# A change to a kernel

A Trainium2 kernel in Tile for eight cores. Each change is traced through the code before it is run; then its result is given, and at the end why.

## The inputs

From the reference program:

~~~python
D_MODEL = 1024
BATCH = 1
SEQ = 512
DEPTH = 2
EXPAND = 2
BRANCH = EXPAND * D_MODEL
N_HEADS = 16
QK_HALF = 64
V_DIM = 2 * QK_HALF
QK_WIDTH = N_HEADS * 2 * QK_HALF
N_MIXERS = 2
CHUNK = 128
SGU_GROUPS = 16
SGU_GROUP_DIM = BRANCH // SGU_GROUPS
N_BUCKETS = 32
MAX_DISTANCE = 128
Q_BLOCK = 128
EPS = 1e-6
N_ATTN = (DEPTH + 1) // 2
N_SGU = DEPTH // 2
kernel_name = "hybrid_diffattn_chunked_sgu"
_drawn_inputs = setup_float32
def setup_float32(seed: int = 0) -> dict:
    key = jax.random.key(0)
    ks = jax.random.split(key, 17)
    f32 = jnp.float32
    n = lambda k, shape, s: jax.random.normal(k, shape, f32) * s
    return {
        "x": n(ks[0], (BATCH, SEQ, D_MODEL), 1.0),
        "rel_bias": n(ks[1], (N_BUCKETS, N_HEADS), 0.5),
        "attn_norm": 1.0 + n(ks[2], (N_ATTN, D_MODEL), 0.02),
        "attn_w_in": n(ks[3], (N_ATTN, D_MODEL, 2 * QK_WIDTH + 2 * BRANCH), D_MODEL ** -0.5),
        "attn_lam_q1": n(ks[4], (N_ATTN, QK_HALF), 0.1),
        "attn_lam_k1": n(ks[5], (N_ATTN, QK_HALF), 0.1),
        "attn_lam_q2": n(ks[6], (N_ATTN, QK_HALF), 0.1),
        "attn_lam_k2": n(ks[7], (N_ATTN, QK_HALF), 0.1),
        "attn_subln": 1.0 + n(ks[8], (N_ATTN, V_DIM), 0.02),
        "attn_w_out": n(ks[9], (N_ATTN, BRANCH, D_MODEL), BRANCH ** -0.5),
        "sgu_norm": 1.0 + n(ks[10], (N_SGU, D_MODEL), 0.02),
        "sgu_w_in": n(ks[11], (N_SGU, D_MODEL, 3 * BRANCH), D_MODEL ** -0.5),
        "sgu_v_norm": 1.0 + n(ks[12], (N_SGU, BRANCH), 0.02),
        "sgu_w_s": n(ks[13], (N_SGU, SGU_GROUPS, CHUNK, CHUNK), CHUNK ** -0.5),
        "sgu_b_s": 1.0 + n(ks[14], (N_SGU, SGU_GROUPS, CHUNK), 0.02),
        "sgu_w_out": n(ks[15], (N_SGU, BRANCH, D_MODEL), BRANCH ** -0.5),
        "final_norm": 1.0 + n(ks[16], (D_MODEL,), 0.02),
    }
def setup_float32(seed=0):
    import zlib
    import numpy as np
    out = dict(_drawn_inputs(seed))
    spreads = {}
    factors = {'attn_lam_k1': 3.421,
     'attn_lam_q2': 3.625,
     'attn_subln': 5.257,
     'sgu_norm': 3.438,
     'sgu_v_norm': 8.0,
     'sgu_b_s': 6.214,
     'final_norm': 2.856}
    for name, (base, spread) in spreads.items():
        noise = np.random.default_rng([zlib.crc32(name.encode()), seed]).standard_normal(out[name].shape)
        drawn = base * np.exp(spread * noise) if base else spread * noise
        out[name] = __import__('jax').numpy.asarray(drawn.astype(out[name].dtype))
    for name, factor in factors.items():
        out[name] = (out[name] * factor).astype(out[name].dtype)
    return out
def setup_inputs():
    return {k: jnp.asarray(v).astype(jnp.bfloat16) for k, v in setup_float32(0).items()}
~~~

## The kernel

This version passes the check below. Lines that stand in the diff are not repeated here, as marked.

~~~python
import math
import numpy as np
import concourse.bass as bass
from concourse import mybir
AF = mybir.ActivationFunctionType
OP = mybir.AluOpType
AX = mybir.AxisListType
BF = mybir.dt.bfloat16
F32 = mybir.dt.float32
CORE = ("core_a", "core_b", "hbm")
ALL = [list(range(8))]
EPS = 1e-6
def input_shard_spec():
    return {
        "rel_bias": (None, CORE),
        "sgu_v_norm": (None, CORE),
        "sgu_w_s": (None, CORE, None, None),
        "sgu_b_s": (None, CORE, None),
    }
def _bucket(n):
    if n < 16:
        return n
    big = 16 + int(np.float32(np.log(np.float32(n) / np.float32(16))) / np.float32(math.log(8.0)) * np.float32(16))
    return min(big, 31)
def kernel(tc, ins, outs):
    nc = tc.nc
    V, S, G, T, SP = nc.vector, nc.scalar, nc.gpsimd, nc.tensor, nc.sync
    import ml_dtypes
    cst = np.zeros((128, 512), np.float32)
    cst[:, 0:128] = np.eye(128)
    cst[:, 128:256] = np.eye(128)[::-1]
    cst[:, 256:384] = np.triu(np.ones((128, 128)))
    cst[:, 384:512] = 1.0
    oh = np.zeros((33, 640), np.float32)
    for j in range(640):
        n = 511 - j
        if n >= 0:
            oh[_bucket(n), j] = 1.0
        else:
            oh[32, j] = 1.0
    cst_d = nc.inline_tensor(cst.astype(ml_dtypes.bfloat16), name="cst_tab")
    oh_d = nc.inline_tensor(oh.astype(ml_dtypes.bfloat16), name="oh_tab")
    rb_d = nc.dram_tensor("rb_scratch", [2, 640], BF)
    with tc.sbuf_pool(name="sb", bufs=1) as sb, tc.sbuf_pool(name="wk", bufs=3) as wk, \
         tc.psum_pool(name="psA", bufs=3) as psA, tc.psum_pool(name="psB", bufs=2) as psB, \
         tc.psum_pool(name="psC", bufs=2) as psC, tc.psum_pool(name="psD", bufs=1) as psD:
        def t(name, shape, dt=BF):
            return sb.tile(shape, dt, name=name)
        yA = [t(f"yA{h}", [128, 8, 64]) for h in range(2)]
        hA = [t(f"hA{i}", [128, 4, 8, 64]) for i in range(2)]
        vss = t("vss", [128, 8, 4], F32)
        zA = [t(f"zA{h}", [128, 8, 64]) for h in range(2)]
        fin_all = t("fin_all", [64, 8, 1024])
        shared = [*yA, *hA, vss, *zA, fin_all]
        with tc.collective(replica_groups=ALL, shared_outs=[s[:] for s in shared], sems=8) as cc:
            sem = iter(cc.sems)
            def a2a(dst, src):
                s = next(sem)
                inc = cc.remote_dma_broadcast_einops(dst[:], src, remote_sem=s, rearrange="R p (S f) -> S p R f")
                cc.wait_inc(s, inc, acquire=[dst[:]])
            def ag(dst, src, pat="R p f -> S p R f"):
# ... lines 62 to 151 stand in the diff
            V.tensor_reduce(ls[:], lp[:], AX.X, OP.add)
            le = t("le", [1, 2], F32)
            S.activation(le[:], ls[:], AF.Exp)
            nl1 = t("nl1", [1, 1], F32)
            lam_init = 0.8 - 0.6 * math.exp(0.0)
            V.tensor_tensor(nl1[:], le[:, 1:2], le[:, 0:1], OP.subtract)
# ... lines 158 to 180 stand in the diff
                    for k in range(8):
                        T.matmul(pj[:, (s - 2) * 256:(s - 1) * 256], hT[:, k, b * 128:(b + 1) * 128], w[:, s, k, :],
                                 start=(k == 0), stop=(k == 7))
                V.tensor_copy(vs[:, b, :], pj[:, 0:256])
                th = wk.tile([128, 256], F32, name="th")
                S.activation(th[:], pj[:, 256:512], AF.Tanh, scale=0.5)
                V.scalar_tensor_tensor(sg[:, b, :], th[:], 1.0, pj[:, 256:512], OP.add, OP.mult)
            nm = t("nm", [128, 2, 4, 2], F32)
            ll = t("ll", [128, 2, 4, 2], F32)
# ... lines 190 to 195 stand in the diff
                Ps[h, i] = P
                for f in range(2):
                    sp = psA.tile([128, 512], F32, name="sp", tag="A")
                    lo, hi = 64 * f, 64 * f + 64
                    T.matmul(sp[:, 0:n], Jm, Gb[:, h, 512 - n:512], start=True, stop=False)
# ... lines 201 to 214 stand in the diff
                    T.matmul(pt[:, j * 128:(j + 1) * 128], P[:, 1, j * 128:(j + 1) * 128], dg[:], start=False, stop=True)
                aT = wk.tile([128, 512], BF, name="aT")
                if i % 2 == 0:
# ... lines 218 to 308 stand in the diff
                T.transpose(wtp[:, g * 128:(g + 1) * 128], wsr[:, g, :], ident)
                V.tensor_tensor(wT[:, g, :], wtp[:, g * 128:(g + 1) * 128], triT, OP.mult)
            bB = t("bB", [128, 256])
            bp = psB.tile([128, 256], F32, name="bp", tag="B")
            T.matmul(bp[:], ones[0:1, :], bsr[:], start=True, stop=True)
            V.tensor_scalar(bB[:], bp[:], 0.5, None, OP.mult)
            gv = t("gv", [128, 2], F32)
# ... lines 316 to 324 stand in the diff
                        T.matmul(acc[:, o * 64:(o + 1) * 64], wt[:, r, h, o * 128:(o + 1) * 128], act[:, r, :],
                                 start=(r == 0), stop=(r == 7))
            xTf = xT[:].rearrange("p k f -> p (k f)")
            acc0 = psA.tile([128, 512], F32, name="acc0", tag="A")
            outproj(acc0, wo, yA[0], 0)
            x1p = wk.tile([128, 512], F32, name="x1p", tag="th2")
            V.tensor_tensor(x1p[:], acc0[:], xTf, OP.add)
# ... lines 332 to 350 stand in the diff
                                r1f[:].unsqueeze(1).broadcast_to([128, 4, 64]), OP.mult)
# ... lines 352 to 375 stand in the diff
                gp = psB.tile([128, 512], F32, name="gp", tag="B")
                for k in range(8):
                    T.matmul(gp[:], w2[:, 2, k, g * 128:(g + 1) * 128], hsl(k, 0, 8), start=(k == 0), stop=(k == 7))
                th = wk.tile([128, 512], F32, name="th2")
                S.activation(th[:], gp[:], AF.Tanh, scale=0.5)
                m = wk.tile([128, 512], BF, name="mm")
                V.scalar_tensor_tensor(m[:], th[:], 1.0, gp[:], OP.add, OP.mult)
                up = psB.tile([128, 512], F32, name="up", tag="B")
                for k in range(8):
                    T.matmul(up[:], w2[:, 0, k, g * 128:(g + 1) * 128], hsl(k, 0, 8), start=(k == 0), stop=(k == 7))
                V.tensor_tensor(m2[g][:], up[:], m[:], OP.mult)
# ... lines 387 to 393 stand in the diff
                                           bB[:, g * 128:(g + 1) * 128], OP.mult, OP.add)
                return yb
            def zout(g, yb):
                V.tensor_tensor(zT[g][:], yb[:].rearrange("p b f -> p (b f)"), m2[g][:], OP.mult)
                a2a(zA[g], zT[g][:])
            gate_u(0)
            y0 = mix(0)
            zout(0, y0)
            y1 = mix(1)
            gate_u(1)
            zout(1, y1)
            acc2 = psA.tile([128, 512], F32, name="acc2", tag="A")
            outproj(acc2, wp, zA[0], 0)
            x2p = wk.tile([128, 512], F32, name="x2p", tag="th2")
            V.tensor_tensor(x2p[:], acc2[:], x1[:], OP.add)
            acc3 = psA.tile([128, 512], F32, name="acc3", tag="A")
            outproj(acc3, wp, zA[1], 1)
            x2 = wk.tile([128, 512], F32, name="x2", tag="th2")
            V.tensor_tensor(x2[:], acc3[:], x2p[:], OP.add)
            sq2 = wk.tile([128, 512], BF, name="sq2", tag="mm")
            S.activation(sq2[:], x2[:], AF.Square)
# ... lines 415 to 431 stand in the diff
~~~

## The check

Each version is built for the chip and then run in the instruction-level simulator with its race detector on. The run must end, and the outputs must be finite and agree with the reference within bounds. A version can fail by a data race, a semaphore race, a deadlock, NaN or inf, wrong values, a read of memory that it has not written, or a refusal by the build. The simulator fills memory that was never written with NaN and refuses most reads of bytes that still belong to an earlier tile. Tile gives a tile its slot at its first write; tiles of one tag take their slots in the order in which the code first writes them, while other ready work may be reordered; a deadlock over slots is found when the kernel is built.

## Change 1, to the kernel above

~~~diff
--- before.py
+++ after.py
@@ -62,90 +62,103 @@
                 s = next(sem)
                 inc = cc.remote_dma_broadcast_einops(dst[:], src, remote_sem=s, repeat=pat)
                 cc.wait_inc(s, inc, acquire=[dst[:]])
+            pid = SP.partition_id()
+            ms_ = tc.manual_schedule(engines={mybir.EngineType.PE})
+            ms_.__enter__()
             jkt = t("jkt", [128, 1024])
-            pid = SP.partition_id()
             xs = t("xs", [128, 4, 1024])
             for i in range(4):
                 S.dma_start(out=xs[:, i, :], in_=ins["x"][0, i * 128:(i + 1) * 128, :])
-            C = t("C", [128, 512])
-            SP.dma_start(out=C[:], in_=cst_d[:])
-            ident, Jm, triT, ones = C[:, 0:128], C[:, 128:256], C[:, 256:384], C[:, 384:512]
-            grow = t("grow", [27, 128])
-            SP.dma_start(out=grow[0:8, :], in_=ins["attn_norm"][0].rearrange("(k p) -> k p", p=128))
-            wi = ins["attn_w_in"][0].rearrange("(k p) (s c) -> p k s c", p=128, c=256)
-            w = t("w", [128, 4, 8, 256])
-            for s in range(2):
-                SP.dma_start(out=w[:, s, :, :], in_=wi[:, :, bass.ds(pid + 8 * s, 1), :])
-            SP.dma_start(out=grow[8:16, :], in_=ins["sgu_norm"][0].rearrange("(k p) -> k p", p=128))
-            SP.dma_start(out=grow[16:24, :], in_=ins["final_norm"].rearrange("(k p) -> k p", p=128))
-            SP.dma_start(out=grow[24:25, :], in_=ins["attn_subln"][:, :])
-            SP.dma_start(out=grow[25:27, :], in_=ins["sgu_v_norm"][0].rearrange("(k p) -> k p", p=128))
+            C = t("C", [128, 384])
+            SP.dma_start(out=C[:], in_=cst_d[:, 0:384])
+            ident, Jm, triT = C[:, 0:128], C[:, 128:256], C[:, 256:384]
             ohs = t("ohs", [33, 640])
             SP.dma_start(out=ohs[:], in_=oh_d[:])
             tab = t("tab", [33, 2])
             V.memset(tab[32:33, :], -1e30)
             SP.dma_start(out=tab[0:32, :], in_=ins["rel_bias"][:, :])
+            grow = t("grow", [27, 128])
+            G.dma_start(out=grow[0:8, :], in_=ins["attn_norm"][0].rearrange("(k p) -> k p", p=128))
+            wi = ins["attn_w_in"][0].rearrange("(k p) (s c) -> p k s c", p=128, c=256)
+            w = t("w", [128, 4, 8, 256])
+            def load_w(s, a, b):
+                return SP.dma_start(out=w[:, s, a:b, :], in_=wi[:, a:b, bass.ds(pid + 8 * s, 1), :])
+            load_w(0, 0, 4)
+            load_w(0, 4, 8)
+            load_w(1, 0, 8)
+            ones = t("ones", [128, 128])
+            G.memset(ones[:], 1.0)
+            rsb = t("rsb", [2, 640])
+            for a, b in ((0, 512), (512, 640)):
+                rp = psB.tile([128, 512], F32, name="rp", tag="B")
+                T.matmul(rp[0:2, 0:b - a], tab[:, :], ohs[:, a:b], start=True, stop=True)
+                V.tensor_copy(rsb[:, a:b], rp[0:2, 0:b - a])
+            load_w(2, 0, 8)
+            load_w(3, 0, 8)
+            SP.dma_start(out=rb_d[:, :], in_=rsb[:])
+            Gb = t("Gb", [128, 2, 512])
+            SP.dma_start(out=Gb[:], in_=bass.AP(rb_d, 0, [[1, 128], [640, 2], [1, 512]]))
             lv = t("lv", [1, 4, 64])
-            for i, nm in enumerate(["attn_lam_q1", "attn_lam_q2", "attn_lam_k1", "attn_lam_k2"]):
-                SP.dma_start(out=lv[:, i, :], in_=ins[nm][:, :])
+            for i, nm_ in enumerate(["attn_lam_q1", "attn_lam_q2", "attn_lam_k1", "attn_lam_k2"]):
+                G.dma_start(out=lv[:, i, :], in_=ins[nm_][:, :])
+            G.dma_start(out=grow[8:16, :], in_=ins["sgu_norm"][0].rearrange("(k p) -> k p", p=128))
+            G.dma_start(out=grow[16:24, :], in_=ins["final_norm"].rearrange("(k p) -> k p", p=128))
+            G.dma_start(out=grow[24:25, :], in_=ins["attn_subln"][:, :])
+            G.dma_start(out=grow[25:27, :], in_=ins["sgu_v_norm"][0].rearrange("(k p) -> k p", p=128))
             xm = t("xm", [64, 1024])
-            for s in range(2, 4):
-                SP.dma_start(out=w[:, s, :, :], in_=wi[:, :, bass.ds(pid + 8 * s, 1), :])
             SP.dma_start(out=xm[:], in_=ins["x"][0].rearrange("(r p) d -> p r d", p=64)[:, bass.ds(pid, 1), :])
-            wsr = t("wsr", [128, 2, 128])
-            SP.dma_start(out=wsr[:], in_=ins["sgu_w_s"][0].rearrange("g t s -> t g s"))
-            bsr = t("bsr", [1, 256])
-            SP.dma_start(out=bsr[:], in_=ins["sgu_b_s"][:, :, :].rearrange("o g t -> o (g t)"))
             wo = t("wo", [128, 8, 2, 1024])
             wod = ins["attn_w_out"][0].rearrange("(r h p) d -> p r h d", p=128, h=2)
             for h in range(2):
                 for q in range(2):
                     SP.dma_start(out=wo[:, q * 4:q * 4 + 4, h, :], in_=wod[:, q * 4:q * 4 + 4, h, :])
+            wsr = t("wsr", [128, 2, 128])
+            SP.dma_start(out=wsr[:], in_=ins["sgu_w_s"][0].rearrange("g t s -> t g s"))
+            bsr = t("bsr", [1, 256])
+            SP.dma_start(out=bsr[:], in_=ins["sgu_b_s"][:, :, :].rearrange("o g t -> o (g t)"))
             si = ins["sgu_w_in"][0].rearrange("(k p) (s c) -> p k s c", p=128, c=256)
             w2 = t("w2", [128, 3, 8, 256])
             for s in (1, 2, 0):
                 SP.dma_start(out=w2[:, s, :, :], in_=si[:, :, bass.ds(pid + 8 * s, 1), :])
             wp = t("wp", [128, 8, 2, 1024])
             wpd = ins["sgu_w_out"][0].rearrange("(r h p) d -> p r h d", p=128, h=2)
-            for h in range(2):
-                for q in range(4):
-                    SP.dma_start(out=wp[:, q * 2:q * 2 + 2, h, :], in_=wpd[:, q * 2:q * 2 + 2, h, :])
-            mhalf = t("mhalf", [128, 64], F32)
-            G.memset(mhalf[:], -0.5)
-            def rsq(out, in_):
-                n = in_.shape[-1]
-                G.tensor_tensor(out, in_, mhalf[0:in_.shape[0], 0:n], OP.pow)
-            ss = t("ss", [128, 4], F32)
-            rs = t("rs", [128, 4], F32)
-            xn = t("xn", [128, 4, 1024])
-            hT = t("hT", [128, 8, 512])
-            for i in range(4):
-                jk = jkt
-                S.activation(jk[:, :], xs[:, i, :], AF.Square, accum_out=ss[:, i:i + 1])
-                ms = wk.tile([128, 1], F32, name="ms")
-                V.tensor_scalar(ms[:], ss[:, i:i + 1], 1.0 / 1024, EPS, OP.mult, OP.add)
-                rsq(rs[:, i:i + 1], ms[:])
-                V.tensor_scalar(xn[:, i, :], xs[:, i, :], rs[:, i:i + 1], None, OP.mult)
-            gps = psB.tile([128, 27], BF, name="gps", tag="B")
+            I32 = mybir.dt.int32
+            def newton(out, x, shape, tag):
+                y = wk.tile(shape, F32, name="nwy", tag=tag + "y")
+                a = wk.tile(shape, F32, name="nwa", tag=tag + "a")
+                V.tensor_scalar(y[:].bitcast(I32), x.bitcast(I32), -0.5, float(0x5f3759df), OP.mult, OP.add)
+                for it in range(2):
+                    V.scalar_tensor_tensor(a[:], y[:], -0.5, y[:], OP.mult, OP.mult)
+                    V.tensor_tensor(a[:], a[:], x, OP.mult)
+                    V.scalar_tensor_tensor(out if it == 1 else y[:], a[:], 1.5, y[:], OP.add, OP.mult)
+            def warm(n, cols=128):
+                for _ in range(n):
+                    wt_ = psD.tile([128, 512], F32, name="warm", tag="D")
+                    T.matmul(wt_[:, 0:cols], warmt[:, 0:128], warmt[:, 0:cols], start=True, stop=True)
+            warmt = t("warmt", [128, 512])
+            V.memset(warmt[:], 0.0)
+            warm(24)
+            gps = psB.tile([128, 8], BF, name="gps", tag="B")
             T.transpose(gps[:, 0:8], grow[0:8, :], ident[0:8, 0:8])
             gc = t("gc", [128, 27], F32)
             V.tensor_copy(gc[:, 0:8], gps[:, 0:8])
-            for k in range(8):
-                tp = psB.tile([128, 512], BF, name="tp", tag="B")
-                for i in range(4):
-                    T.transpose(tp[:, i * 128:(i + 1) * 128], xn[:, i, k * 128:(k + 1) * 128], ident)
-                if k % 2 == 0:
-                    V.tensor_scalar(hT[:, k, :], tp[:], gc[:, k:k + 1], None, OP.mult)
-                else:
-                    S.activation(hT[:, k, :], tp[:], AF.Copy, scale=gc[:, k:k + 1])
-            rsb = t("rsb", [2, 640])
-            for a, b in ((0, 512), (512, 640)):
-                rp = psB.tile([128, 512], F32, name="rp", tag="B")
-                T.matmul(rp[0:2, 0:b - a], tab[:, :], ohs[:, a:b], start=True, stop=True)
-                V.tensor_copy(rsb[:, a:b], rp[0:2, 0:b - a])
-            SP.dma_start(out=rb_d[:, :], in_=rsb[:])
-            Gb = t("Gb", [128, 2, 512])
-            SP.dma_start(out=Gb[:], in_=bass.AP(rb_d, 0, [[1, 128], [640, 2], [1, 512]]))
+            ss = t("ss", [128, 4], F32)
+            rs = t("rs", [128, 4], F32)
+            hT = t("hT", [128, 8, 512])
+            for i in range(4):
+                S.activation(jkt[:, :], xs[:, i, :], AF.Square, accum_out=ss[:, i:i + 1])
+                ms = wk.tile([128, 1], F32, name="ms")
+                V.tensor_scalar(ms[:], ss[:, i:i + 1], 1.0 / 1024, EPS, OP.mult, OP.add)
+                newton(rs[:, i:i + 1], ms[:], [128, 1], "n1")
+                xn = wk.tile([128, 1024], BF, name="xn", bufs=2)
+                V.tensor_scalar(xn[:], xs[:, i, :], rs[:, i:i + 1], None, OP.mult)
+                tp = psC.tile([128, 8, 128], BF, name="tp", tag="C")
+                for k in range(8):
+                    T.transpose(tp[:, k, :], xn[:, k * 128:(k + 1) * 128], ident)
+                V.tensor_tensor(hT[:, 0:6, i * 128:(i + 1) * 128], tp[:, 0:6, :],
+                                gc[:, 0:6].unsqueeze(2).broadcast_to([128, 6, 128]), OP.mult)
+                for k in (6, 7):
+                    S.activation(hT[:, k, i * 128:(i + 1) * 128], tp[:, k, :], AF.Copy, scale=gc[:, k:k + 1])
             lp = t("lp", [1, 2, 64], F32)
             V.tensor_tensor(lp[:], lv[:, 0:2, :], lv[:, 2:4, :], OP.mult)
             ls = t("ls", [1, 2], F32)
@@ -158,23 +171,20 @@
             V.tensor_scalar(nl1[:], nl1[:], -lam_init, None, OP.add)
             onef = t("onef", [1, 128], F32)
             V.memset(onef[:], 1.0)
-            nlp = psB.tile([128, 1], F32, name="nlp", tag="B")
-            T.matmul(nlp[:], onef[:], nl1[:], start=True, stop=True)
             nlam = t("nlam", [128, 1], F32)
-            V.tensor_copy(nlam[:], nlp[:])
             qT = [t(f"qT{h}", [128, 512]) for h in range(2)]
             kT = [t(f"kT{h}", [128, 512]) for h in range(2)]
             vs = t("vs", [128, 4, 256])
             sg = t("sg", [128, 4, 256])
-            def proj_qk(h):
-                for s, dst in ((0, qT[h]), (1, kT[h])):
-                    pj = psB.tile([128, 512], F32, name="pj", tag="B")
-                    for k in range(8):
-                        T.matmul(pj[:], w[:, s, k, h * 128:(h + 1) * 128], hT[:, k, :], start=(k == 0), stop=(k == 7))
-                    if s == 0:
-                        S.activation(dst[:], pj[:], AF.Copy, scale=0.125)
-                    else:
-                        V.tensor_copy(dst[:], pj[:])
+            def proj(s, h):
+                dst = (qT, kT)[s][h]
+                pj = psB.tile([128, 512], F32, name="pj", tag="B")
+                for k in range(8):
+                    T.matmul(pj[:], w[:, s, k, h * 128:(h + 1) * 128], hT[:, k, :], start=(k == 0), stop=(k == 7))
+                if s == 0:
+                    S.activation(dst[:], pj[:], AF.Copy, scale=0.125)
+                else:
+                    V.tensor_copy(dst[:], pj[:])
             def proj_vg(b):
                 pj = psB.tile([128, 512], F32, name="pj", tag="B")
                 for s in (2, 3):
@@ -190,6 +200,7 @@
             rl = t("rl", [128, 2, 4, 2], F32)
             cf = t("cf", [128, 2, 4], F32)
             Ps = {}
+            dgs = {}
             def scores(h, i):
                 n = (i + 1) * 128
                 P = wk.tile([128, 2, 512], BF, name="P")
@@ -201,14 +212,19 @@
                     T.matmul(sp[:, 0:n], qT[h][lo:hi, i * 128:(i + 1) * 128], kT[h][lo:hi, 0:n], start=False, stop=True)
                     V.tensor_reduce(nm[:, h, i, f:f + 1], sp[:, 0:n], AX.X, OP.max, negate=True)
                     S.activation(P[:, f, 0:n], sp[:, 0:n], AF.Exp, bias=nm[:, h, i, f:f + 1], accum_out=ll[:, h, i, f:f + 1])
-            ops = {}
-            def attnv(h, i):
-                n = (i + 1) * 128
-                P = Ps[h, i]
                 V.reciprocal(rl[:, h, i, :], ll[:, h, i, :])
                 V.scalar_tensor_tensor(cf[:, h, i:i + 1], ll[:, h, i, 0:1], nlam[:], rl[:, h, i, 1:2], OP.mult, OP.mult)
                 dg = wk.tile([128, 128], BF, name="dg")
                 V.tensor_scalar(dg[:], ident, cf[:, h, i:i + 1], None, OP.mult)
+                dgs[h, i] = dg
+            ops = {}
+            oss = t("oss", [128, 2, 4], F32)
+            orr = t("orr", [128, 2, 4], F32)
+            yT = [t(f"yT{h}", [128, 512]) for h in range(2)]
+            aTs = {}
+            def probT(h, i):
+                n = (i + 1) * 128
+                P, dg = Ps[h, i], dgs[h, i]
                 pt = psC.tile([128, 512], F32, name="pt", tag="C")
                 for j in range(i + 1):
                     T.matmul(pt[:, j * 128:(j + 1) * 128], P[:, 0, j * 128:(j + 1) * 128], ident, start=True, stop=False)
@@ -218,91 +234,81 @@
                     V.tensor_copy(aT[:, 0:n], pt[:, 0:n])
                 else:
                     S.activation(aT[:, 0:n], pt[:, 0:n], AF.Copy)
-                if i == 0:
+                aTs[h, i] = aT
+            def av(h, i):
+                if h not in ops:
                     ops[h] = psD.tile([128, 512], F32, name="ops", tag="D")
-                o = ops[h]
+                o, aT = ops[h], aTs[h, i]
                 for j in range(i + 1):
                     T.matmul(o[:, i * 128:(i + 1) * 128], aT[:, j * 128:(j + 1) * 128], vs[:, j, h * 128:(h + 1) * 128],
                              start=(j == 0), stop=(j == i))
-            oss = t("oss", [128, 2, 4], F32)
-            orr = t("orr", [128, 2, 4], F32)
-            yT = [t(f"yT{h}", [128, 512]) for h in range(2)]
-            def finish_head(h):
-                o = ops[h]
-                for i in range(4):
-                    jk = jkt[:, 0:128]
-                    S.activation(jk[:, :], o[:, i * 128:(i + 1) * 128], AF.Square, accum_out=oss[:, h, i:i + 1])
-                r1 = rl[:, h, :, 0]
-                tm = wk.tile([128, 4], F32, name="tm")
-                V.tensor_tensor(tm[:], oss[:, h, :], r1, OP.mult)
+                S.activation(jkt[:, 0:128], o[:, i * 128:(i + 1) * 128], AF.Square, accum_out=oss[:, h, i:i + 1])
+            def stats(h, a, b):
+                r1 = rl[:, h, a:b, 0]
+                tm = wk.tile([128, b - a], F32, name="tm", tag=f"tm{b - a}")
+                V.tensor_tensor(tm[:], oss[:, h, a:b], r1, OP.mult)
                 V.tensor_tensor(tm[:], tm[:], r1, OP.mult)
                 V.tensor_scalar(tm[:], tm[:], 1.0 / 128, EPS, OP.mult, OP.add)
-                tp = wk.tile([128, 4], F32, name="tpw")
-                rsq(tp[:], tm[:])
-                V.tensor_tensor(orr[:, h, :], tp[:], r1, OP.mult)
-                yp = psC.tile([128, 512], BF, name="yp", tag="C")
-                for i in range(4):
-                    y = wk.tile([128, 128], BF, name="y")
-                    V.scalar_tensor_tensor(y[:], o[:, i * 128:(i + 1) * 128], orr[:, h, i:i + 1],
-                                           sg[:, i, h * 128:(h + 1) * 128], OP.mult, OP.mult)
-                    T.transpose(yp[:, i * 128:(i + 1) * 128], y[:], ident)
-                V.tensor_scalar(yT[h][:], yp[:], gc[:, 24:25], 0.5 * (1.0 - lam_init), OP.mult, OP.mult)
+                tq = wk.tile([128, b - a], F32, name="tq", tag=f"tq{b - a}")
+                newton(tq[:], tm[:], [128, b - a], f"n{b - a}")
+                V.tensor_tensor(orr[:, h, a:b], tq[:], r1, OP.mult)
+            yps = {}
+            def yout(h, i):
+                if h not in yps:
+                    yps[h] = psC.tile([128, 512], BF, name="yp", tag="C")
+                y = wk.tile([128, 128], BF, name="y")
+                V.scalar_tensor_tensor(y[:], ops[h][:, i * 128:(i + 1) * 128], orr[:, h, i:i + 1],
+                                       sg[:, i, h * 128:(h + 1) * 128], OP.mult, OP.mult)
+                T.transpose(yps[h][:, i * 128:(i + 1) * 128], y[:], ident)
+            def ysend(h):
+                V.tensor_scalar(yT[h][:], yps[h][:], gc[:, 24:25], 0.5 * (1.0 - lam_init), OP.mult, OP.mult)
                 a2a(yA[h], yT[h][:])
-            proj_qk(0)
+            proj(0, 0)
+            proj(1, 0)
+            nlp = psB.tile([128, 1], F32, name="nlp", tag="B")
+            T.matmul(nlp[:], onef[:], nl1[:], start=True, stop=True)
+            V.tensor_copy(nlam[:], nlp[:])
+            scores(0, 3)
+            proj(0, 1)
+            scores(0, 2)
+            proj(1, 1)
+            scores(0, 1)
+            proj_vg(0)
             scores(0, 0)
-            proj_vg(0)
-            scores(0, 1)
+            probT(0, 3)
             proj_vg(1)
-            attnv(0, 0)
-            scores(0, 2)
+            probT(0, 2)
+            scores(1, 3)
             proj_vg(2)
-            attnv(0, 1)
-            scores(0, 3)
+            probT(0, 1)
+            scores(1, 2)
             proj_vg(3)
-            attnv(0, 2)
-            proj_qk(1)
-            attnv(0, 3)
-            scores(1, 3)
-            finish_gains = psB.tile([128, 27], BF, name="gps2", tag="B")
-            T.transpose(finish_gains[:], grow[:], ident[0:27, 0:27])
-            V.tensor_copy(gc[:, 8:27], finish_gains[:, 8:27])
-            finish_head(0)
-            scores(1, 2)
-            attnv_order = [3, 2, 1, 0]
+            probT(0, 0)
+            for i in (3, 2, 1, 0):
+                av(0, i)
+            scores(1, 1)
+            probT(1, 3)
+            gp2 = psB.tile([128, 27], BF, name="gps2", tag="B")
+            T.transpose(gp2[:], grow[:], ident[0:27, 0:27])
+            V.tensor_copy(gc[:, 8:27], gp2[:, 8:27])
+            scores(1, 0)
+            stats(0, 0, 4)
+            probT(1, 2)
+            for i in range(4):
+                yout(0, i)
+            ysend(0)
+            av(1, 3)
+            probT(1, 1)
+            av(1, 2)
+            probT(1, 0)
+            av(1, 1)
+            av(1, 0)
+            stats(1, 0, 4)
             xT = t("xT", [128, 8, 64])
             xp = psB.tile([128, 512], BF, name="xp", tag="B")
             for k in range(8):
                 T.transpose(xp[:, k * 64:(k + 1) * 64], xm[:, k * 128:(k + 1) * 128], ident[0:64, 0:64])
             V.tensor_copy(xT[:].rearrange("p k f -> p (k f)"), xp[:])
-            ops[1] = None
-            o1 = psD.tile([128, 512], F32, name="ops", tag="D")
-            ops[1] = o1
-            def attnv1(i):
-                n = (i + 1) * 128
-                P = Ps[1, i]
-                V.reciprocal(rl[:, 1, i, :], ll[:, 1, i, :])
-                V.scalar_tensor_tensor(cf[:, 1, i:i + 1], ll[:, 1, i, 0:1], nlam[:], rl[:, 1, i, 1:2], OP.mult, OP.mult)
-                dg = wk.tile([128, 128], BF, name="dg")
-                V.tensor_scalar(dg[:], ident, cf[:, 1, i:i + 1], None, OP.mult)
-                pt = psC.tile([128, 512], F32, name="pt", tag="C")
-                for j in range(i + 1):
-                    T.matmul(pt[:, j * 128:(j + 1) * 128], P[:, 0, j * 128:(j + 1) * 128], ident, start=True, stop=False)
-                    T.matmul(pt[:, j * 128:(j + 1) * 128], P[:, 1, j * 128:(j + 1) * 128], dg[:], start=False, stop=True)
-                aT = wk.tile([128, 512], BF, name="aT")
-                if i % 2 == 0:
-                    V.tensor_copy(aT[:, 0:n], pt[:, 0:n])
-                else:
-                    S.activation(aT[:, 0:n], pt[:, 0:n], AF.Copy)
-                for j in range(i + 1):
-                    T.matmul(o1[:, i * 128:(i + 1) * 128], aT[:, j * 128:(j + 1) * 128], vs[:, j, 128:256],
-                             start=(j == 0), stop=(j == i))
-            attnv1(3)
-            scores(1, 1)
-            attnv1(2)
-            scores(1, 0)
-            attnv1(1)
-            attnv1(0)
-            finish_head(1)
             wT = t("wT", [128, 2, 128])
             wtp = psB.tile([128, 256], BF, name="wtp", tag="B")
             for g in range(2):
@@ -316,9 +322,12 @@
             V.tensor_scalar(gv[:], gc[:, 25:27], 0.5, None, OP.mult)
             Gs = t("Gs", [128, 8, 64])
             Gf = t("Gf", [128, 8, 64])
-            for k in range(8):
-                G.tensor_scalar(Gs[:, k, :], ones[:, 0:64], gc[:, 8 + k:9 + k], None, OP.mult)
-                G.tensor_scalar(Gf[:, k, :], ones[:, 0:64], gc[:, 16 + k:17 + k], None, OP.mult)
+            for o_, c0 in ((Gs, 8), (Gf, 16)):
+                V.tensor_copy(o_[:], gc[:, c0:c0 + 8].unsqueeze(2).broadcast_to([128, 8, 64]))
+            warm(10)
+            for i in range(4):
+                yout(1, i)
+            ysend(1)
             def outproj(acc, wt, act, h):
                 for o in range(8):
                     for r in range(8):
@@ -332,19 +341,24 @@
             acc1 = psA.tile([128, 512], F32, name="acc1", tag="A")
             outproj(acc1, wo, yA[1], 1)
             x1 = t("x1", [128, 512], F32)
-            V.tensor_tensor(x1[:], acc1[:], x1p[:], OP.add)
+            last_x1 = V.tensor_tensor(x1[:], acc1[:], x1p[:], OP.add)
+            for h in range(2):
+                for q in range(4):
+                    d_ = SP.dma_start(out=wp[:, q * 2:q * 2 + 2, h, :], in_=wpd[:, q * 2:q * 2 + 2, h, :])
+                    if h == 0:
+                        tc.add_manual_dep(d_.ins, last_x1.ins.name, mybir.DependencyInfo(
+                            mybir.DependencyClass.Sync, mybir.DependencyReason.DATA), reason="keep the link free")
             sq = wk.tile([128, 512], BF, name="sq", tag="mm")
             S.activation(sq[:], x1[:], AF.Square)
             xg = wk.tile([128, 512], BF, name="xg", tag="mm")
             V.tensor_tensor(xg[:], x1[:], Gs[:].rearrange("p k f -> p (k f)"), OP.mult)
             sps = psB.tile([128, 64], F32, name="sps", tag="B")
             for k in range(8):
-                T.matmul(sps[:], ones, sq[:, k * 64:(k + 1) * 64], start=(k == 0), stop=(k == 7))
+                T.matmul(sps[:], ones[:], sq[:, k * 64:(k + 1) * 64], start=(k == 0), stop=(k == 7))
             m1 = t("m1", [128, 64], F32)
             V.tensor_scalar(m1[:], sps[:], 1.0 / 1024, EPS, OP.mult, OP.add)
-            r1t = t("r1t", [128, 1, 64], BF)
             r1f = t("r1f", [128, 64], F32)
-            rsq(r1f[:], m1[:])
+            newton(r1f[:], m1[:], [128, 64], "n64")
             h2 = t("h2", [128, 8, 64])
             for i in range(2):
                 V.tensor_tensor(h2[:, i * 4:i * 4 + 4, :], xg[:].rearrange("p (k f) -> p k f", f=64)[:, i * 4:i * 4 + 4, :],
@@ -352,24 +366,23 @@
                 ag(hA[i], h2[:, i * 4:i * 4 + 4, :], "R p k f -> S p k R f")
             def hsl(k, r0, r1):
                 return hA[k // 4][:, k % 4, r0:r1, :].rearrange("p r f -> p (r f)")
+            warm(30)
             vr = t("vr", [128, 4, 256])
             vsum = t("vsum", [128, 4], F32)
             for b in range(4):
                 vp = psA.tile([128, 256], F32, name="vp", tag="A")
                 for k in range(8):
                     T.matmul(vp[:], hsl(k, 2 * b, 2 * b + 2), w2[:, 1, k, :], start=(k == 0), stop=(k == 7))
-                jk = jkt[:, 0:256]
-                S.activation(jk[:, :], vp[:], AF.Square, accum_out=vsum[:, b:b + 1])
+                S.activation(jkt[:, 0:256], vp[:], AF.Square, accum_out=vsum[:, b:b + 1])
                 V.tensor_copy(vr[:, b, :], vp[:])
             ag(vss, vsum[:])
             vst = t("vst", [128, 4], F32)
             V.tensor_reduce(vst[:], vss[:].rearrange("p r b -> p b r"), AX.X, OP.add)
             V.tensor_scalar(vst[:], vst[:], 1.0 / 2048, EPS, OP.mult, OP.add)
             vrs = t("vrs", [128, 4], F32)
-            rsq(vrs[:], vst[:])
-            vn = vr
+            newton(vrs[:], vst[:], [128, 4], "n4")
             for b in range(4):
-                V.tensor_scalar(vn[:, b, :], vr[:, b, :], vrs[:, b:b + 1], None, OP.mult)
+                V.tensor_scalar(vr[:, b, :], vr[:, b, :], vrs[:, b:b + 1], None, OP.mult)
             zT = [t(f"zT{g}", [128, 512]) for g in range(2)]
             m2 = [t(f"m2{g}", [128, 512]) for g in range(2)]
             def gate_u(g):
@@ -387,7 +400,7 @@
             def mix(g):
                 yp = psC.tile([128, 512], F32, name="yps", tag="C")
                 for b in range(4):
-                    T.matmul(yp[:, b * 128:(b + 1) * 128], vn[:, b, g * 128:(g + 1) * 128], wT[:, g, :], start=True, stop=True)
+                    T.matmul(yp[:, b * 128:(b + 1) * 128], vr[:, b, g * 128:(g + 1) * 128], wT[:, g, :], start=True, stop=True)
                 yb = t(f"yb{g}", [128, 4, 128])
                 for b in range(4):
                     V.scalar_tensor_tensor(yb[:, b, :], yp[:, b * 128:(b + 1) * 128], gv[:, g:g + 1],
@@ -415,17 +428,18 @@
             x2g = wk.tile([128, 512], BF, name="x2g", tag="mm")
             V.tensor_tensor(x2g[:], x2[:], Gf[:].rearrange("p k f -> p (k f)"), OP.mult)
             sp2 = psB.tile([64, 1], F32, name="sp2", tag="B")
+            fp = psC.tile([64, 1024], BF, name="fp", tag="C")
             for k in range(8):
                 T.matmul(sp2[:], sq2[:, k * 64:(k + 1) * 64], ones[:, 0:1], start=(k == 0), stop=(k == 7))
-            fp = psC.tile([64, 1024], BF, name="fp", tag="C")
             for k in range(8):
                 T.transpose(fp[:, k * 128:(k + 1) * 128], x2g[:, k * 64:(k + 1) * 64], ident)
             m3 = t("m3", [64, 1], F32)
             V.tensor_scalar(m3[:], sp2[:], 1.0 / 1024, EPS, OP.mult, OP.add)
             r3 = t("r3", [64, 1], F32)
-            rsq(r3[:], m3[:])
+            newton(r3[:], m3[:], [64, 1], "n1b")
             fin = xm
             V.tensor_scalar(fin[:, 0:512], fp[:, 0:512], r3[:], None, OP.mult)
             S.activation(fin[:, 512:1024], fp[:, 512:1024], AF.Copy, scale=r3[:])
             ag(fin_all, fin[:])
+            ms_.__exit__(None, None, None)
         SP.dma_start(out=outs[0][0].rearrange("(r p) d -> p r d", p=64), in_=fin_all[:])
~~~

### Trace

1. Hunks, in order.
 - `manual_schedule(engines={PE})` is entered before the loads and left after `ag(fin_all, ...)`. `C` shrinks to 384 columns and `ones` becomes a tile set by `G.memset`. DMAs move between SP and G. `rsb`/`Gb` come earlier.
 - `rsq` (G pow) is replaced by `newton` on V. `warm`/`warmt` are new, and `warm` writes psD tag "D". `xn` becomes a 2-slot wk tile. `tp` moves to tag "C".
 - `proj_qk` becomes `proj(s, h)`, and the `nlp` matmul moves after two projections.
 - `dg` is now made in `scores`. `attnv` is split into `probT` and `av`, `finish_head` into `stats`, `yout` and `ysend`. The call order is new.
 - `Gs`/`Gf` are filled by V. `warm(10)` stands before `yout(1, i)`. The `wp` DMAs move after `x1`, with a manual dependency.
 - `warm(30)` follows the two hA gathers. `vn` becomes `vr`. `fp` is declared earlier.

2. Are the new operands written before they are read? `ones` comes from `G.memset(ones[:], 1.0)`, and its uses in `bp`, `sps` and `sp2` follow. `warmt` comes from `V.memset(warmt[:], 0.0)` just before `warm(24)`. `gc[:, 0:8]` is written from `gps` before the hT scaling, and columns 8 to 26 from `gp2` before `gc[:, 24:25]` in `ysend(0)`. `nlam` is copied from `nlp` ahead of `scores(0, 3)`. `tab` row 32 comes from the memset and rows 0:32 from a DMA, both before `rp`. All of these close.

3. Is `newton` legal and accurate? `x.bitcast(I32)` times -0.5 plus 0x5f3759df is computed in fp32 and converted on output. The low bits are rounded, which only perturbs a seed. Two steps of y(1.5 - 0.5·x·y²) follow, giving a relative error of a few 1e-6. The last step writes `out` from `a` and `y`. Operands are fp32 SBUF on V with matching shapes: [128,1], [128,4], [128,64], [64,1]. No fault here.

4. PSUM shapes. `tp` is 8·128 bf16 = 2048 bytes, one bank. V reads k 0..5 and ACT reads k 6 and 7 of it; Tile serializes two engines on the same bank, so this is not a collision. In `av`, the group of each i ends before the next i starts, so a start flag clears only bits of finished groups; the Trainium skill's PSUM page says `first_mm` clears bits and leaves data. `pt` likewise finishes each j before the next. Both close.

5. Wk slots for `P`, three of them, PE in code order. First writes are (0,3), (0,2), (0,1), (0,0). The fourth needs the slot of P(0,3), released by `probT(0, 3)`, which follows `scores(0, 0)` on PE. Does PE stall? The matmuls of `scores(0, 0)` write `sp` in tag "A" (tiles 7 and 8), which need tiles 4 and 5 released; their Exps wrote P(0,2) and P(0,1), already holding slots. So PE reaches `probT(0, 3)`, which needs only P(0,3), its `dg` and a "C" slot. The Exp into P(0,0) then proceeds. The three `dg` slots follow the same chain. Middle trip: `scores(1, 3)` needs P(0,2), released by the preceding `probT(0, 2)`. Last: `scores(1, 0)` needs P(1,3), released by `probT(1, 3)`. No cycle.

6. `aT`, three slots. aT(0,0) needs aT(0,3) released by `av(0, 3)`, which comes after `probT(0, 0)` on PE. The matmuls of `probT(0, 0)` write `pt` only, so PE moves on to `av(0, 3)`, which frees it; `av(0, 0)` is the last of the four. For head 1, aT(1,0) needs aT(1,3), freed by `av(1, 3)` before it. "C": yp for head 0 needs `pt(1,3)`; `pt(1,0)` needs yp for head 0, freed by `ysend(0)`, a V op whose inputs PE has already supplied. This one also holds.

7. psD tag "D" has one slot (`bufs=1`). Sequence of first writes: 24 warm tiles, `ops` for head 0, `ops` for head 1, ten warm tiles, then thirty.
 - ops[1] is first written by `av(1, 3)`, needing ops[0] released. Its readers are the Squares in `av(0, *)` and the four V ops in `yout(0, i)`.
 - The `yout(0, i)` transposes stand before `av(1, 3)`, so ops[0] frees.

8. Now `warm(10)`. The code reads `warm(10)`, then `for i in range(4): yout(1, i)`. The first warm matmul writes a new "D" tile, so it needs ops[1] released. Readers of ops[1] include `V.scalar_tensor_tensor(y[:], ops[h][:, i * 128:(i + 1) * 128], ...)` for i = 0, 1, 2, 3, all issued after `warm(10)` in code. V is another engine and could run them ahead; can all four run without PE?
 - `y = wk.tile([128, 128], BF, name="y")` comes from `wk`, `bufs=3`. Head 0 used y1..y4, and head 1 uses y5..y8.
 - y5, y6 and y7 take the slots of y2, y3 and y4, released by head 0's transposes, already behind on PE.
 - y8 (i = 3) needs y5's slot. y5 is read by `T.transpose(yps[h][:, 0:128], y[:], ident)` of `yout(1, 0)`.
 - That transpose is on PE after `warm(10)`, and PE is under `tc.manual_schedule`, so on its name it keeps code order.
 The chain: the warm matmul waits for ops[1] released; that waits for the fourth V read; that waits for y5's slot; that waits for a PE transpose queued behind the warm matmul. It closes on itself.

9. Could something break the cycle? A fourth `y` slot would, but `yout` passes no `bufs`, and the pool says 3. PE taking the transposes before the warm matmul would, but the manual schedule covers PE until `ms_.__exit__` at the end. The exact contract of `manual_schedule` is not in the printed code; code order on PE is the evident meaning of its use, with warm-up matmuls placed at chosen points. Tile's allocation order also agrees: a release depends on every accessor, so ops[1] cannot be given away with a pending read.

10. Remaining places. `warm(30)` comes after `yout(1, *)`, and its "D" predecessor is the tenth warm tile, so nothing binds there. `fp` declared earlier is still first written by its transpose. The `wp` dependency on `last_x1` points forward from V to SP, and `wp` is read only by the later `outproj(acc2, ...)`. The eight semaphores serve yA twice, hA twice, vss, zA twice and fin_all, unchanged in count. SBUF falls: `xn` drops from 8192 to 4096 bytes per partition against about 1 KiB for `warmt` and some 2 KiB of Newton tiles.

11. Weighing. Values, operands and space show no fault. The slot cycle over the single "D" slot and the three `y` slots is met on every schedule that keeps PE in code order, and it is met while the build is still allocating slots. Deadlock is expected, with doubt remaining only over how `manual_schedule` orders PE.

Verdict before the run: it deadlocks (chance of passing: 8 in 100).

### Result

The version deadlocked.

~~~text
concourse.bass_interp.DeadlockException: Deadlock detected!
Tile warm_789 (needed by I-790, InstMatmult from kernel.py::137) is waiting for a slot of tag 'D' of pool 'psD' (bufs=1); all of that tag's slots are held by ops_720.
Tile y_819 (needed by I-820, InstTensorScalarPtr from kernel.py::260) is waiting for a slot of tag 'y' (without tag= or offset=, a tile's tag is its name) of pool 'wk' (bufs=3); all of that tag's slots are held by y_810, y_813, y_816.
If the tiles on a line above must be live at the same time, raise bufs= for their tag or give some of them another tag.
Core 0, ins I-792, InstMatmult from kernel.py::137 deadlocked waiting for instruction I-790, InstMatmult from kernel.py::137 to start in instruction I-792
Core 0, ins I-794, InstMatmult from kernel.py::137 deadlocked waiting for instruction I-792, InstMatmult from kernel.py::137 to start in instruction I-794
Core 0, ins I-812, InstMatmult from kernel.py::262 deadlocked waiting for instruction I-808, InstMatmult from kernels/tile_own_9
~~~

## Trying a fix

Step 8: `warm_789` is the first tile of `warm(10)`, `ops_720` is ops[1], `y_819` is y8, and `y_810`, `y_813`, `y_816` are y5 to y7. PSUM's eight banks are all assigned, so a fourth `y` slot is the smaller cure and leaves `warm(10)` in place.

~~~diff
--- before.py
+++ after.py
@@ -257,5 +257,5 @@
                 if h not in yps:
                     yps[h] = psC.tile([128, 512], BF, name="yp", tag="C")
-                y = wk.tile([128, 128], BF, name="y")
+                y = wk.tile([128, 128], BF, name="y", bufs=4)
                 V.scalar_tensor_tensor(y[:], ops[h][:, i * 128:(i + 1) * 128], orr[:, h, i:i + 1],
                                        sg[:, i, h * 128:(h + 1) * 128], OP.mult, OP.mult)
~~~

With four slots, y5 to y8 reuse those of y1 to y4, whose transposes precede `warm(10)` on PE. All four V reads of ops[1] can then finish, which frees tag "D". The cost is 256 bytes per partition. The remaining risk is a fault that the deadlock hid, in the `wp` dependency, in `newton` or in a left-out line; the slot orders of tags "B" and "C" show no further cycle. Chance of passing: 86 in 100.

The patched version passed the check.

The run confirms that a fourth `y` slot breaks the cycle and that nothing hidden behind it fails the check; the patched version was not run on a chip. The patch cures the fault for 256 bytes per partition. `warm(10)` still waits for all four V reads of ops[1], so it cannot overlap `stats(1, 0, 4)`. Placing `warm(10)` after the `yout(1, i)` loop should also break the cycle, since the transposes that release the `y` slots would then precede it on PE; that version was not run.

## Why change 1 failed

The deciding rule is that a slot stays held until every accessor of its tile is done, while `manual_schedule(engines={PE})` keeps PE in written order. It follows from the code and the message. In the passing kernel, `finish_head(1)` read the last printed "D" tile, and no later "D" writer stood before its transposes, so three `y` slots were enough.

On a chip. The build stops while the instructions are being ordered, so no program exists and nothing reaches a chip.

The trace in hindsight. Step 8 decided it, including the count by which y8 needs y5's slot, and step 7 supplied the single "D" slot. Step 9 rested on a guess at the contract of `manual_schedule`; the message, with matmuls waiting on the earlier warm matmul, bears out that PE kept code order. Step 9 also named the repair, a fourth `y` slot, and the patched version passed with it. The slot chains of steps 5 and 6 hold in that run too, and no second fault appeared. Step 10 is wrong that `wp` is read only by `outproj(acc2, ...)`: `outproj(acc3, wp, zA[1], 1)` reads it as well. The manual dependency is also added only for the `h == 0` loads. Neither point bears on the deadlock.

To carry over. When filler matmuls are added to an engine kept in code order, check whose PSUM slot their tag takes, and whether the last reader of that tile needs something, such as a slot of a rotating SBUF tag, that only later work on the same engine releases.
